# A change to a kernel

A Trainium2 kernel in Tile. Each change is traced through the code before it is run; then its result is given, and at the end why.

## The inputs

From the reference program:

~~~python
D_MODEL = 1024
BATCH = 1
SEQ = 1024
DEPTH = 1
D_MIX = D_MODEL
D_POOL = D_MIX // 2
D_SSM = D_MIX - D_POOL
POOL_WINDOWS = (2, 4, 8, 16)
N_POOL_GROUPS = len(POOL_WINDOWS)
POOL_GROUP = D_POOL // N_POOL_GROUPS
SSM_GROUP = 16
N_SSM_GROUPS = D_SSM // SSM_GROUP
SSM_STATE = 64
D_FF = -(-8 * D_MODEL // (3 * 256)) * 256
RMS_EPS = 1e-6
DT_MIN = 1e-3
DT_MAX = 1e-1
MLA_HEADS = 8
QK_NOPE_DIM = 64
QK_ROPE_DIM = 32
QK_HEAD_DIM = QK_NOPE_DIM + QK_ROPE_DIM
V_HEAD_DIM = 64
Q_LORA_RANK = 384
KV_LORA_RANK = 256
ROPE_THETA = 10000.0
Q_BLOCK = 128
RWKV_HEADS = 8
RWKV_HEAD_DIM = 64
RWKV_DIM = RWKV_HEADS * RWKV_HEAD_DIM
DECAY_LORA = 64
AAA_LORA = 64
GATE_LORA = 128
GN_EPS = RWKV_HEAD_DIM * 1e-5
MLA_COLS = Q_LORA_RANK + KV_LORA_RANK + QK_ROPE_DIM
RWKV_COLS = 3 * RWKV_DIM + DECAY_LORA + AAA_LORA + GATE_LORA
GATE_COLS = 2 * D_MODEL
IN_COLS = MLA_COLS + RWKV_COLS + GATE_COLS
D_FF_2 = 4 * D_MODEL
PLE_DIM = 256
_first_inputs = second_inputs
def setup_inputs(seed=0):
    out = dict(first_inputs(seed))
    for name, value in second_inputs(seed + 1).items():
        if name != "x":
            out[name + "_2"] = value
    return out
def setup_inputs(seed=0):
    import zlib
    import numpy as np
    out = dict(_drawn_inputs(seed))
    spreads = {}
    factors = {'lam_re': 8.0, 'b_glu': 3.994, 'g_ple_2': 4.704}
    for name, (base, spread) in spreads.items():
        noise = np.random.default_rng([zlib.crc32(name.encode()), seed]).standard_normal(out[name].shape)
        drawn = base * np.exp(spread * noise) if base else spread * noise
        out[name] = __import__('jax').numpy.asarray(drawn.astype(out[name].dtype))
    for name, factor in factors.items():
        out[name] = (out[name] * factor).astype(out[name].dtype)
    return out
~~~

## The kernel

This version passes the check below. Parts that the changes do not touch are left out, as marked.

~~~python
import math
from contextlib import ExitStack, contextmanager
import numpy as np
import concourse.bass as bass
import concourse.tile as tile
from concourse import mybir
F32 = mybir.dt.float32
F32R = mybir.dt.float32r
I32 = mybir.dt.int32
AF = mybir.ActivationFunctionType
ALU = mybir.AluOpType
PSUM = bass.MemoryType.PSUM
P = 128
T = 1024
D = 1024
H = 512
NK = D // P
FF1 = 22
FF2 = 32
EPS = 1e-6
TWO_PI = 2.0 * math.pi
MAGIC = 12582912.0
SIN_SCALE = 6.283185
# ... lines 24 to 26 left out
QK_SCALE = 96.0 ** -0.5
LN2_A = 0.693359375
LN2_B = math.log(2.0) - LN2_A
VECS = [
    ("norm_mix", 8), ("pool_scale", 4), ("b_glu", 4), ("norm_ffn", 8),
    ("g_mix_2", 8), ("g_q_a_2", 3), ("g_kv_a_2", 2), ("mu_rwkv_2", 14),
    ("w0_2", 4), ("a0_2", 4), ("k_k_2", 4), ("k_a_2", 4), ("r_k_2", 4),
    ("ln_x_w_2", 4), ("ln_x_b_2", 4), ("g_ffn_2", 8), ("g_ple_2", 8),
]
VOFF = {}
# ... lines 37 to 40 left out
NVEC = _o
class Kernel:
    def __init__(self, ctx, tc, a):
# ... lines 44 to 47 left out
        self.cp = ent(tc.tile_pool(name="cp", bufs=1))
        self.sp = ent(tc.tile_pool(name="sp", bufs=1))
        self.wp = ent(tc.tile_pool(name="wp", bufs=2))
        self.tp = ent(tc.tile_pool(name="tp", bufs=2))
        self.dp = ent(tc.tile_pool(name="dp", bufs=1, space=bass.MemoryType.DRAM))
        self.NS, self.SC = 38, 1040
        self.cst = self.cp.tile([P, a["cst"].shape[1]], F32, name="cst")
        self.vec = self.cp.tile([P, NVEC], F32, name="vec")
        self.ident = self.cst[:, 0:128]
    def nm(self, s):
        self.n += 1
        return f"{s}_{self.n}"
    def slot(self, name, dt=F32, cols=1024):
        t = self.sp.tile([P, self.SC], dt, tag="S", name=self.nm(name), bufs=self.NS)
        return t[:, :cols]
    def chain(self):
        return self.pp.tile([P, 512], F32, tag="chain", name=self.nm("chain"), bufs=2)
    @contextmanager
    def psum(self, nbig, nps):
        with self.tc.tile_pool(name=self.nm("pp"), bufs=1, space=PSUM) as self.pp:
            self.nbig, self.nps = nbig, nps
            yield
    def big(self):
        return self.pp.tile([P, 1024], F32, tag="big", name=self.nm("big"), bufs=self.nbig)
    def ps(self):
        return self.pp.tile([P, 512], F32, tag="ps", name=self.nm("ps"), bufs=self.nps)
    def halves(self, x):
        n = x.shape[1] // 2
        return x[:, 0:n], x[:, n:2 * n]
    def tiny(self, cols, dt=F32, tag=None, bufs=None):
        return self.tp.tile([P, cols], dt, tag=tag or f"t{cols}", name=self.nm("t"), bufs=bufs or (2 if cols > 32 or cols == 16 else 4))
    def col(self, name, i):
        o = VOFF[name] + i
        return self.vec[:, o:o + 1]
    def split(self, x, hi, lo, scale=None):
        nc = self.nc
        if scale is None:
            nc.scalar.copy(hi, x)
            nc.vector.tensor_tensor(lo, x, hi.bitcast(F32), ALU.subtract)
        else:
            nc.scalar.activation(hi, x, AF.Identity, scale=scale)
            nc.vector.scalar_tensor_tensor(lo, x, scale, hi.bitcast(F32), ALU.mult, ALU.subtract)
    def half_pair(self, name):
        t = self.slot(name, F32R)
        return t[:, 0:H], t[:, H:2 * H]
    def split_halves(self, x, name, scale=None):
        nc = self.nc
        out = [self.half_pair(name) for _ in range(2)]
        xs = [x[:, half * H:half * H + H] for half in range(2)]
        if scale is None:
            scale = 1.0
        for (hi, lo), xh in zip(out, xs):
            nc.scalar.activation(hi, xh, AF.Identity, scale=scale)
        for (hi, lo), xh in zip(out, xs):
            nc.vector.scalar_tensor_tensor(lo, xh, scale, hi.bitcast(F32), ALU.mult, ALU.subtract)
        return out
    def weights(self, src, keep=False, n=1024):
        raw = self.wp.tile([P, 1024], F32, tag="wr", name=self.nm("wr"), bufs=2)[:, :n]
        self.nc.sync.dma_start(raw, src)
        if keep:
            w = tuple(self.slot("wk", F32R)[:, :n] for _ in range(2))
        else:
            w = tuple(self.wp.tile([P, 1024], F32R, tag=t, name=self.nm(t), bufs=2)[:, :n] for t in ("wh", "wl"))
        self.split(raw, *w)
        return w
    def mm3(self, ps, w, x, start, stop):
        nc = self.nc
        nc.tensor.matmul(ps, lhsT=w[0], rhs=x[0], start=start, stop=False)
        nc.tensor.matmul(ps, lhsT=w[0], rhs=x[1], start=False, stop=False)
        nc.tensor.matmul(ps, lhsT=w[1], rhs=x[0], start=False, stop=stop)
    def rsqrt(self, ss, n, scale, eps):
        nc = self.nc
        v = self.tiny(n, tag=f"rv{n}")
        nc.vector.tensor_scalar(v, ss, scale, eps, ALU.mult, ALU.add)
        yi = self.tiny(n, I32, tag=f"rj{n}")
        nc.vector.tensor_scalar(yi, v.bitcast(I32), -0.5, 1597463007.0, ALU.mult, ALU.add)
        h = self.tiny(n, tag=f"rh{n}")
        nc.vector.tensor_scalar(h, v, -0.5, None, ALU.mult)
        y = yi.bitcast(F32)
        for _ in range(3):
            q = self.tiny(n, tag=f"rq{n}")
            if n == 1:
                nc.vector.scalar_tensor_tensor(q, y, h, y, ALU.mult, ALU.mult)
            else:
                nc.vector.tensor_tensor(q, y, h, ALU.mult)
                nc.vector.tensor_tensor(q, q, y, ALU.mult)
            y2 = self.tiny(n, tag=f"ry{n}")
            nc.vector.scalar_tensor_tensor(y2, q, 1.5, y, ALU.add, ALU.mult)
            y = y2
        return y
    def sumsq(self, tiles):
        nc = self.nc
        n = len(tiles)
        ss = self.tiny(n, tag=f"ss{n}")
        xs = []
        for i, x in enumerate(tiles):
            s = self.slot("xs")
            nc.scalar.activation(s, x, AF.Square, accum_out=ss[:, i:i + 1])
            xs.append(s)
        return ss, xs
    def scaled(self, tiles):
        ss, xs = self.sumsq(tiles)
        rs = self.rsqrt(ss, len(tiles), 1.0 / D, EPS)
        for i, x in enumerate(tiles):
            self.nc.vector.tensor_scalar(xs[i], x, rs[:, i:i + 1], None, ALU.mult)
        return xs
    def norm_t_half(self, xs, g, out):
        nc = self.nc
        n = 1 if self.nps else 2
        for k in range(0, NK, n):
            ps = (self.ps, self.chain)[k % 2]() if self.nps else self.big()
            for k2 in range(n):
                for i in range(4):
                    c = (4 * k2 + i) * P
                    nc.tensor.transpose(ps[:, c:c + P], xs[i][:, (k + k2) * P:(k + k2 + 1) * P], self.ident)
            banks = [(ps[:, k2 * H:k2 * H + H], *out[k + k2], self.col(g, k + k2)) for k2 in range(n)]
            for bank, hi, lo, c in banks:
                nc.scalar.activation(hi, bank, AF.Identity, scale=c)
            for bank, hi, lo, c in banks:
                nc.vector.scalar_tensor_tensor(lo, bank, c, hi.bitcast(F32), ALU.mult, ALU.subtract)
    def norm_t(self, res, g, groups=(3, 1), scaled=None):
        out = [[None, None] for _ in range(NK)]
        def norm_half(half):
            for k in range(NK):
                out[k][half] = self.half_pair("hn")
            if scaled:
                xs = scaled[4 * half:4 * half + 4]
            else:
                xs, t = [], 4 * half
                for n in groups:
                    xs += self.scaled(res[t:t + n])
                    t += n
            self.norm_t_half(xs, g, [o[half] for o in out])
        return out, norm_half
    def units_steps(self, ws, x, nk=NK, w_off=0):
        ps = [self.big() for _ in ws]
        for half in range(2):
            for p, w in zip(ps, ws):
                for k in range(nk):
                    wk = tuple(w_[:, w_off + k * P:w_off + (k + 1) * P] for w_ in w)
                    self.mm3(p[:, half * H:half * H + H], wk, x[k][half], k == 0, k == nk - 1)
            yield ps
    def units_t(self, ws, x, nk=NK, w_off=0):
        return list(self.units_steps(ws, x, nk, w_off))[-1]
    def norm_units(self, norm_half, x, ws):
        norm_half(0)
        if callable(ws):
            ws = ws()
        st = self.units_steps(ws, x)
        next(st)
        norm_half(1)
        return next(st)
    def unit_t(self, w, x, nk=NK, w_off=0):
        return self.units_t([w], x, nk, w_off)[0]
    def tok_matmul(self, x, w, evac):
        for t in range(8):
            ps = self.big()
            c = (t % 4) * P
            for n in range(2):
                sl = slice(n * H, n * H + H)
                for k in range(len(x)):
                    xk = tuple(v[:, c:c + P] for v in x[k][t // 4])
                    self.mm3(ps[:, sl], xk, tuple(v[:, sl] for v in w[k]), k == 0, k == len(x) - 1)
            evac(t, ps)
    def exp_small(self, x, n):
        nc = self.nc
        tt = lambda: self.tiny(n, tag=f"ex{n}")
        xc = tt()
        nc.vector.tensor_scalar(xc, x, -87.0, 87.0, ALU.max, ALU.min)
        k = tt()
        nc.vector.tensor_scalar(k, xc, 1.0 / math.log(2.0), MAGIC, ALU.mult, ALU.add)
        nc.vector.tensor_scalar(k, k, MAGIC, None, ALU.subtract)
        r = tt()
        nc.vector.scalar_tensor_tensor(r, k, -LN2_A, xc, ALU.mult, ALU.add)
# ... lines 222 to 231 left out
    def turns(self, out, phi, n):
        nc = self.nc
        k = self.tiny(n, tag=f"tk{n}")
        nc.vector.tensor_scalar(k, phi, 1.0 / TWO_PI, MAGIC, ALU.mult, ALU.add)
        nc.vector.tensor_scalar(k, k, MAGIC, None, ALU.subtract)
        nc.vector.scalar_tensor_tensor(out, k, -PI2_A, phi, ALU.mult, ALU.add)
        nc.vector.scalar_tensor_tensor(out, k, -PI2_B, out, ALU.mult, ALU.add)
        nc.vector.scalar_tensor_tensor(out, k, -PI2_C, out, ALU.mult, ALU.add)
        nc.vector.tensor_scalar(out, out, 1.0 / TWO_PI, None, ALU.mult)
        nc.vector.tensor_scalar(out, out, 0.5, -0.5, ALU.min, ALU.max)
    def cmul(self, o_r, o_i, a, b, shape):
        nc = self.nc
        t = self.slot("cm", cols=shape[0] * shape[1])
        t = t.rearrange("p (j g) -> p j g", j=shape[0])
        nc.vector.tensor_tensor(o_r, a[0], b[0], ALU.mult)
        nc.vector.tensor_tensor(t, a[1], b[1], ALU.mult)
        nc.vector.tensor_tensor(o_r, o_r, t, ALU.subtract)
        nc.vector.tensor_tensor(o_i, a[0], b[1], ALU.mult)
        t2 = self.slot("cm", cols=shape[0] * shape[1])
        t2 = t2.rearrange("p (j g) -> p j g", j=shape[0])
        nc.vector.tensor_tensor(t2, a[1], b[0], ALU.mult)
        nc.vector.tensor_tensor(o_i, o_i, t2, ALU.add)
    def ssm_params(self):
        nc, a = self.nc, self.a
        G = 32
# ... lines 257 to 261 left out
        s0, s1 = self.slot("ssm_p", cols=1040), self.slot("ssm_p", cols=1040)
        used = [0, 0]
        def take(i, n):
            used[i] += n * G
            return (s0, s1)[i][:, used[i] - n * G:used[i]]
        prm = take(1, 3)
        nc.scalar.dma_start(prm, a["ssm_s"])
        dsk = self.tp.tile([16, G], F32, tag="dsk", name="dsk", bufs=1)
# ... lines 270 to 281 left out
        nc.scalar.activation(sn, tn, AF.Sin, scale=SIN_SCALE)
        nc.scalar.activation(cs, ta, AF.Sin, scale=-SIN_SCALE, bias=self.cst[:, 259:260])
        v3 = lambda q: q.rearrange("p (j g) -> p j g", g=G)
        pr, pi, prs = (v3(take(0, 9)) for _ in range(3))
# ... lines 286 to 300 left out
        for o, p1, p2, op in ((cr, (nr, lr), (ni, li), ALU.add), (ci, (ni, lr), (nr, li), ALU.subtract)):
# ... lines 302 to 327 left out
        for o, x0, x1, t0, t1, op in ((w, self.xb, self.yb, self.mr, self.mi, ALU.add),
                                      (ca, self.xc, self.yc, self.prs[:, 1:9], self.pi[:, 1:9], ALU.subtract)):
# ... lines 330 to 334 left out
        c2, s2 = ang, tmp
# ... lines 336 to 339 left out
        nc.scalar.activation(s2, ang, AF.Sin, scale=self.cst[:, 258:259])
        nc.scalar.activation(ang, ang, AF.Abs)
        nc.scalar.activation(c2, c2, AF.Sin, scale=-SIN_SCALE, bias=self.cst[:, 259:260])
# ... lines 343 to 345 left out
        w, ca, c2, s2 = maps
# ... lines 347 to 372 left out
        ca, cas, bct, tt, c2, s2 = prep
# ... lines 374 to 376 left out
        pa, pb = self.big(), self.big()
# ... lines 378 to 387 left out
        st = vb
# ... lines 389 to 399 left out
        ca, cas, bct, tt, c2, s2 = prep
        ut, q1, q2 = states
        ysb = self.slot("ysb").rearrange("p (g c) -> p g c", c=128)
        py = self.big()
# ... lines 404 to 410 left out
    def ssm_fin(self, ysb):
        nc = self.nc
        pt = self.big()
        for j in range(8):
            nc.tensor.transpose(pt[:, j * P:(j + 1) * P], ysb[:, j, :], self.ident)
        yt = self.slot("yt")
        nc.scalar.activation(yt.rearrange("p (c j) -> p c j", j=8), pt.rearrange("p (j c) -> p c j", j=8), AF.Gelu_apprx_tanh)
        return yt, self.split_halves(yt, "yg")
    def ssm_inputs(self, ps, b):
        nc = self.nc
        z = self.zo()
        nc.scalar.copy(z.rearrange("p (j c) -> p j c", j=8), ps.rearrange("p (c j) -> p j c", j=8))
        nc.sync.dma_start(self.usd[b], z)
    def ssm_load(self, b):
        nc = self.nc
        ut = self.slot("ut").rearrange("p (g c) -> p g c", g=8)
        src = self.usd[b].rearrange("(g h) (j c) -> j h g c", h=16, j=8)
        for j in range(8):
            (nc.sync, nc.scalar)[j % 2].dma_start(ut[112 - 16 * j:128 - 16 * j], src[j])
        return ut
    def pool_diff(self, gi, pu):
        nc = self.nc
        w = 2 << gi
# ... lines 434 to 449 left out
    def pool_out(self, gi, d):
        nc = self.nc
        ps = self.big()
        for half in range(2):
            sl = slice(half * H, half * H + H)
            nc.tensor.matmul(ps[:, sl], lhsT=self.wpl[:, gi * P:(gi + 1) * P], rhs=d[:, sl], start=True, stop=True)
        return self.split_halves(ps, "mx", scale=self.col("pool_scale", gi))
    def part_resid(self, mix, w_rows, src, dst):
        nc = self.nc
        for n in range(2):
            sl = slice(n * H, n * H + H)
            w = []
            for k in range(len(mix)):
                raw = self.wp.tile([P, 1024], F32, tag="wr", name=self.nm("wr"), bufs=2)[:, 0:H]
                nc.sync.dma_start(raw, w_rows[k * P:(k + 1) * P, sl])
                w.append(self.half_pair("wk"))
                self.split(raw, *w[-1])
            if n == 0:
                yield
            for t in range(8):
                c = (t % 4) * P
                ps = self.big()[:, 0:H]
                for k in range(len(mix)):
                    self.mm3(ps, tuple(v[:, c:c + P] for v in mix[k][t // 4]), w[k], k == 0, k == len(mix) - 1)
                r = self.slot("r")[:, 0:H]
                nc.scalar.dma_start(r, src[t * P:(t + 1) * P, sl])
                nc.vector.tensor_tensor(r, r, ps, ALU.add)
                nc.sync.dma_start(dst[t * P:(t + 1) * P, sl], r)
                if t % 2:
                    yield
    def block1_mixer(self):
        nc, a = self.nc, self.a
        xs = [self.slot("x") for _ in range(8)]
        for i in range(4):
            (nc.sync, nc.scalar)[i % 2].dma_start(xs[i], a["x"][i * P:(i + 1) * P, :])
        nc.sync.dma_start(self.ident, a["cst"][:, 0:P])
        nc.scalar.dma_start(self.vec, a["vec"])
        xv, norm_half = self.norm_t(xs, "norm_mix", (1, 1, 1, 1))
        pool_w = lambda gi: self.weights(a["w_in_pool"][gi])
        def first_weights():
            w = [pool_w(0), pool_w(1)]
            for i in range(4, 8):
                (nc.sync, nc.scalar)[i % 2].dma_start(xs[i], a["x"][i * P:(i + 1) * P, :])
            nc.scalar.dma_start(self.cst[:, P:], a["cst"][:, P:])
            return w
        pu = self.norm_units(norm_half, xv, first_weights)
        self.wpl = self.slot("wpl")
        nc.scalar.dma_start(self.wpl[:, 0:H], a["w_pool"])
        d = [self.pool_diff(gi, pu[gi]) for gi in range(2)]
        self.ssm_params()
        mix = []
        for gi in (2, 3):
            pu = self.unit_t(pool_w(gi), xv)
            mix.append(self.pool_out(gi - 2, d[gi - 2]))
            d.append(self.pool_diff(gi, pu))
        self.usd = self.dp.tile([4, P, T], F32, name="usd")
        for b in range(4):
            self.ssm_inputs(self.unit_t(self.weights(a["w_in_ssm"][b]), xv), b)
            if b == 0:
                maps = self.ssm_maps(0)
            elif b < 3:
                mix.append(self.pool_out(b + 1, d[b + 1]))
        prep, st, yts, ut = [None] * 4, [None] * 4, [], [None] * 4
        ut[0] = self.ssm_load(0)
        r1 = self.dp.tile([T, D], F32, name="r1")
        fill = self.part_resid(mix, a["w_out"], a["x"], r1)
        next(fill)
        prep[0] = self.ssm_taps(0, maps)
        maps = self.ssm_maps(1)
        next(fill)
        st[0] = self.ssm_states(0, prep[0], ut[0])
        fin = None
        for b in range(4):
            if b < 3:
                ut[b + 1] = self.ssm_load(b + 1)
                prep[b + 1] = self.ssm_taps(b + 1, maps)
            if b < 2:
                maps = self.ssm_maps(b + 2)
            next(fill)
            if fin:
                yts.append(self.ssm_fin(fin))
            fin = self.ssm_out(b, prep[b], st[b])
            if b < 3:
                st[b + 1] = self.ssm_states(b + 1, prep[b + 1], ut[b + 1])
        yts.append(self.ssm_fin(fin))
        for _ in fill:
            pass
        return r1, yts
    def glu(self, yts):
        nc, a = self.nc, self.a
        out = []
        for b2 in range(2):
            wu = self.weights(a["w_glu"][b2])
            for i in range(2):
                b = 2 * b2 + i
                pg = self.unit_t(wu, [y[1] for y in yts], nk=4, w_off=i * H)
                g = self.slot("glu")
                nc.scalar.activation(g, pg, AF.Sigmoid, bias=self.col("b_glu", b))
                nc.vector.tensor_tensor(g, g, yts[b][0], ALU.mult)
                out.append(self.split_halves(g, "mx"))
        return out
    def row_blocks(self, w, k0, n=4):
        return [self.weights(w[(k0 + k) * P:(k0 + k + 1) * P, :], keep=True) for k in range(n)]
    def resid_matmul(self, mix, w, res):
        nc = self.nc
        self.tok_matmul(mix, w, lambda t, ps: nc.vector.tensor_tensor(res[t], ps, res[t], ALU.add))
    def load_res(self, src):
        res = [self.slot(f"r{t}") for t in range(8)]
        for t in range(8):
            self.nc.sync.dma_start(res[t], src[t * P:(t + 1) * P, :])
        return res
    def ffn(self, res, g, chunks, up, act, w_down, last=lambda: None):
        nc = self.nc
        hn, norm_half = self.norm_t(res, g)
        nu = len(up)
        ws = [self.weights(up[i % nu][i // nu], keep=i > 1) for i in range(3)]
        first = self.norm_units(norm_half, hn, ws[0:2])
        f, ws = 0, ws[2:]
        for nch in chunks:
            acts, wd = [], []
            for _ in range(nch):
                if first:
                    ps, first = first[:nu], first[nu:]
                else:
                    ps = [self.unit_t(ws.pop() if ws else self.weights(u[f]), hn) for u in up]
                acts.append(act(*ps))
                wd.append(self.weights(w_down[f * P:(f + 1) * P, :], keep=True))
                f += 1
            def evac(t, ps):
                nc.vector.tensor_tensor(res[t], ps, res[t], ALU.add)
                if t == 3 and f == sum(chunks):
                    last()
            self.tok_matmul(acts, wd, evac)
    def swiglu(self, pg, pu):
        nc = self.nc
        s = self.zo()
        nc.scalar.activation(s, pg, AF.Silu)
        nc.vector.tensor_tensor(s, s, pu, ALU.mult)
        return self.split_halves(s, "a")
    def relu2(self, ps):
        nc = self.nc
        s = self.zo()
        nc.scalar.activation(s, ps, AF.Relu)
        nc.vector.tensor_tensor(s, s, s, ALU.mult)
        return self.split_halves(s, "a")
    def zo(self, cols=T):
        return self.wp.tile([P, T + 1], F32, tag="zo", name=self.nm("zo"), bufs=2)[:, 0:cols]
    def block1(self, x2):
        nc, a = self.nc, self.a
        r1, yts = self.block1_mixer()
        w = self.row_blocks(a["w_out"], 4)
        mix = self.glu(yts)
        res = self.load_res(r1)
        self.resid_matmul(mix, w, res)
        self.ffn(res, "norm_ffn", (3, 3, 3, 3, 3, 3, 4), (a["w_gate"], a["w_up"]), self.swiglu, a["w_down"], self.ple_inputs)
        g = self.slot("gb")
        nc.sync.dma_start(g, a["norm_final"].to_broadcast([P, D]))
        def scaled(ts):
            n = len(ts)
            ss, xs = self.sumsq([res[t] for t in ts])
            ss2 = self.tiny(n, tag=f"ssg{n}")
            for i, t in enumerate(ts):
                nc.vector.tensor_tensor(res[t], res[t], g, ALU.mult)
                nc.scalar.activation(xs[i], res[t], AF.Square, accum_out=ss2[:, i:i + 1])
            rs = self.rsqrt(ss, n, 1.0 / D, EPS)
            nc.vector.tensor_tensor(ss2, ss2, rs, ALU.mult)
            nc.vector.tensor_tensor(ss2, ss2, rs, ALU.mult)
            rs2 = self.rsqrt(ss2, n, 1.0 / D, EPS)
            for i, t in enumerate(ts):
                nc.vector.tensor_scalar(res[t], res[t], rs[:, i:i + 1], None, ALU.mult)
                nc.sync.dma_start(x2[t * P:(t + 1) * P, :], res[t])
                nc.vector.tensor_scalar(xs[i], res[t], rs2[:, i:i + 1], None, ALU.mult)
            return xs
        xs = []
        for t in (0, 4):
            xs += scaled(range(t, t + 3)) + scaled((t + 3,))
        self.ple_proj()
        return self.norm_t(None, "g_mix_2", scaled=xs)
    def rope_tables(self):
        nc, a = self.nc, self.a
        pos_i = self.sp.tile([P, self.SC], I32, tag="S", name=self.nm("pos"), bufs=self.NS)[:, :T]
        nc.sync.dma_start(pos_i, a["positions"].to_broadcast([P, T]))
        pos = self.slot("posf")
        nc.vector.tensor_copy(pos, pos_i)
        out = []
        for i in range(2):
            c = 348 + 3 * i
            ang, k = self.slot("ang"), self.slot("angk")
            nc.vector.tensor_scalar(ang, pos, self.cst[:, 347:348], None, ALU.mult)
            nc.vector.tensor_scalar(k, ang, 1.0 / TWO_PI, self.cst[:, c:c + 1], ALU.mult, ALU.add)
            nc.vector.tensor_scalar(k, k, MAGIC, MAGIC, ALU.add, ALU.subtract)
            for m in (PI2_A, PI2_B, PI2_C):
                nc.vector.scalar_tensor_tensor(ang, k, -m, ang, ALU.mult, ALU.add)
            nc.vector.tensor_scalar(ang, ang, self.cst[:, c + 1:c + 2], 3.1415925, ALU.add, ALU.min)
            nc.vector.tensor_scalar(ang, ang, -3.1415925, None, ALU.max)
            nc.scalar.activation(ang, ang, AF.Sin, scale=self.cst[:, c + 2:c + 3])
            out.append(ang)
        return out
    def latents(self, cl, rs, rt):
        nc = self.nc
        tiles = []
        for o, n, g in self.LATENTS:
            tiles.append([])
            for i in range(n):
                c = self.slot("c")
                nc.sync.dma_start(c, cl[o + i])
                tiles[-1].append(self.split_halves(c, "cl", scale=self.col(g, i)))
        rows = []
        for j in range(2):
            pb = self.big()
            for t in range(8):
                k = 8 * j + t
                nc.tensor.matmul(pb[:, t * P:(t + 1) * P], lhsT=self.ident[0:16, k:k + 1].to_broadcast([16, P]), rhs=rt, start=True, stop=True)
            r = self.slot("rb")
            if j == 0:
                nc.scalar.activation(r, pb, AF.Identity, scale=QK_SCALE)
            else:
                nc.vector.tensor_copy(r, pb)
            rows.append(r)
        return *tiles, rs[:, 8:16], *rows
    def heads(self, hp, out, psum, cq, ckv, kpe, cs, rq, rk):
        nc, a = self.nc, self.a
        halves = (slice(0, H), slice(H, 2 * H))
        def product(w, x, half):
            ps = psum()
            for k in range(len(x)):
                self.mm3(ps, tuple(w_[:, k * P:(k + 1) * P] for w_ in w), x[k][half], k == 0, k == len(x) - 1)
            return ps
        rows = (slice(0, 64), slice(64, 128))
        ks, qs = [self.slot("kh") for _ in range(2)], [self.slot("qh") for _ in range(2)]
        out.extend((qs, ks))
        w = self.weights(a["w_uk"][hp], n=256)
        for half, s in enumerate(halves):
            pk = product(w, ckv, half)
            for e in range(2):
                n0, p0 = rows[e], rows[1 - e]
                nc.vector.tensor_tensor(ks[e][n0, s], pk[n0], rk[n0, s], ALU.mult)
                nc.gpsimd.tensor_copy(ks[e][p0, s], kpe[p0, s])
            yield
        for e in range(2):
            n0, p0 = rows[e], rows[1 - e]
            w = self.weights(a["w_uq"][2 * hp + e], n=384)
            for half, s in enumerate(halves):
                pq = product(w, cq, half)
                nc.vector.tensor_tensor(qs[e][n0, s], pq[n0], rq[n0, s], ALU.mult)
                nc.vector.tensor_tensor(qs[e][p0, s], pq[p0], cs[p0, s], ALU.mult)
                yield
    def attention(self, cq, ckv, rv, rq, rk):
        nc, a = self.nc, self.a
# ... lines 699 to 701 left out
        nc.vector.tensor_tensor(cs, cs, rq, ALU.mult)
        wv = self.weights(a["w_uv"])
        v = [self.slot("v") for _ in range(4)]
        for t in range(8):
            ps = self.ps()
            for k in range(2):
                self.mm3(ps, tuple(x[:, (t % 4) * P:(t % 4 + 1) * P] for x in ckv[k][t // 4]), tuple(x[:, k * H:k * H + H] for x in wv), k == 0, k == 1)
            nc.scalar.activation(v[t // 2][:, (t % 2) * H:(t % 2) * H + H], ps, AF.Identity, scale=rv[:, t:t + 1])
        out = [[None, None] for _ in range(4)]
        qk = [[] for _ in range(4)]
        made = [self.heads(hp, qk[hp], self.chain if hp else self.ps, cq, ckv, kpe, cs, rq, rk) for hp in range(4)]
        for _ in made[0]:
# ... lines 714 to 766 left out
        def advance(n_scores, n_values):
            if len(probs) > n_scores:
                it, p = probs.pop(0)
                ready.append((it, transposed(*it, p)))
            if len(ready) > n_values:
                it, pts = ready.pop(0)
                values(*it, pts)
# ... lines 774 to 782 left out
    def rope_keys(self, hn, w):
        nc, a = self.nc, self.a
        cs, kcs = self.rope_tables()
        pk = self.unit_t(w, hn)
        kpe, t = self.slot("kpe"), self.slot("kpt")
        nc.vector.tensor_tensor(kpe[64:128], pk[0:64], kcs[0:64], ALU.mult)
        nc.vector.tensor_tensor(t[64:128], pk[64:128], kcs[64:128], ALU.mult)
        nc.vector.tensor_tensor(kpe[64:128], kpe[64:128], t[64:128], ALU.add)
        self.rope = self.dp.tile([2, P, T], F32, name="rope")
        nc.sync.dma_start(self.rope[0, 0:64], kpe[64:128])
        nc.sync.dma_start(self.rope[0, 64:128], kpe[64:128])
        nc.sync.dma_start(self.rope[1], cs)
    def rwkv_z(self, norm_half, hn):
        nc, a = self.nc, self.a
        self.zr = self.dp.tile([24, P, T], F32, name="zr")
        omu = self.cp.tile([P, 14], F32, name="omu")
        nc.vector.tensor_scalar(omu, self.vec[:, VOFF["mu_rwkv_2"]:VOFF["mu_rwkv_2"] + 14], -1.0, 1.0, ALU.mult, ALU.add)
        ws = [self.weights(a["w_rwkv"][u]) for u in range(2)]
        w_kpe = self.weights(a["w_kpe"], keep=True)
        first = self.norm_units(norm_half, hn, ws)
        def shift(u, ps, z):
            m = self.zo(1 + T)
            nc.vector.memset(m[:, 0:1], 0.0)
            nc.scalar.activation(m[:, 1:], ps, AF.Identity, scale=self.col("mu_rwkv_2", u))
            nc.vector.scalar_tensor_tensor(z, ps, omu[:, u:u + 1], m[:, 0:T], ALU.mult, ALU.add)
# ... lines 808 to 817 left out
        wl = self.weights(a["w_lora"], keep=True)
# ... lines 819 to 832 left out
        def project(u0):
            for u in range(u0, u0 + 4):
                z = self.zo()
                shift(u, self.unit_t(self.weights(a["w_rwkv"][u]), hn), z)
                nc.sync.dma_start(self.zr[u - 2], z)
# ... lines 838 to 843 left out
    def rwkv(self, hn):
        nc, a = self.nc, self.a
        self.dg = self.dp.tile([4, 2, 2, 2, 2, 4, 32, 32], F32, name="dg_wkv")
        self.t11 = self.dp.tile([4, 2, 2, 2, 4, 32, 32], F32, name="t11_wkv")
        self.ybd = self.dp.tile([4, P, T], F32, name="ybd")
        self.oka = self.cp.tile([P, 4], F32, name="oka")
        nc.vector.tensor_scalar(self.oka, self.vec[:, VOFF["k_a_2"]:VOFF["k_a_2"] + 4], -1.0, 1.0, ALU.mult, ALU.add)
        self.rmask = self.cp.tile([P, 256], F32, name="rmask")
        nc.gpsimd.memset(self.rmask, 1.0)
        nc.gpsimd.memset(self.rmask[:, 0:256:64], 0.0)
        s = self.cp.tile([P, 4, 64], F32, name="wkv_s0")
# ... lines 855 to 857 left out
        live = [[] for _ in range(4)]
# ... lines 859 to 878 left out
    def per_pt(self, out, x, func, scale=1.0, bias=0.0):
        for pt in range(4):
            kw = dict(scale=scale(pt) if callable(scale) else scale, bias=bias(pt) if callable(bias) else bias)
            self.nc.scalar.activation(out[:, pt, :], x(pt), func, **kw)
    def head_sum(self, x):
        out = []
        for i in range(2):
            ps = self.ps()
            self.nc.tensor.matmul(ps, lhsT=self.cst[:, 488:616], rhs=x[:, i * H:i * H + H], start=True, stop=True)
            out.append(ps)
        return out
    def head_rnorm(self, x, scale, bias, floor):
        nc = self.nc
        ps = self.ps()
        for pt in range(4):
            nc.tensor.matmul(ps[32 * pt:32 * pt + 32, 0:256], lhsT=self.cst[:, 872:904], rhs=x[:, pt, :], start=True, stop=True)
        n = self.tp.tile([P, 256], F32, tag="rn", name=self.nm("rn"), bufs=2)
# ... lines 896 to 906 left out
    def wkv_load(self, tb, i, name):
        x = self.slot(name)
        self.nc.sync.dma_start(x.rearrange("p (a t) -> p a t", a=4),
                               self.zr[4 * i:4 * i + 4, :, 256 * tb:256 * tb + 256].rearrange("a p t -> p a t"))
        return x
    def wkv_prep(self, tb, live):
        nc, a = self.nc, self.a
        KAPPA = math.exp(-0.5)
        p4 = lambda x: x.rearrange("p (a t) -> p a t", a=4)
        pc = lambda x: x.rearrange("p (a c t) -> p a c t", a=4, c=4)
# ... lines 917 to 924 left out
        nc.scalar.activation(pi, cum, AF.Exp, scale=KAPPA)
# ... lines 926 to 930 left out
        for i, ps in enumerate(self.head_rnorm(p4(sq), 1.0, 0.0, 1e-12)):
# ... lines 932 to 946 left out
        dp = self.tp.tile([P, 4, 4], F32, tag="dP", name=self.nm("dP"), bufs=2)
# ... lines 948 to 958 left out
        for i, ps in enumerate(self.head_sum(r)):
            nc.vector.tensor_tensor(bv[:, i * H:i * H + H], ps, v[:, i * H:i * H + H], ALU.mult)
        at, bt, uv = [], [], []
# ... lines 962 to 965 left out
        for c2 in range(2):
# ... lines 967 to 996 left out
    def wkv_inverse(self, tb, live):
        nc = self.nc
        ar, at, bt, uv, bv, dp = live
# ... lines 1000 to 1005 left out
        pr = [(q, r, 64 * q + 32 * r) for q in range(2) for r in range(2)]
# ... lines 1007 to 1009 left out
        tmp = self.tp.tile([P, 144], F32, tag="wt3", name=self.nm("wt3"), bufs=1)
# ... lines 1011 to 1047 left out
    def wkv_chain(self, live):
        nc = self.nc
        ar, at, bt, uv, bv, dp, y = live
        ev, od = slice(0, 64), slice(64, 128)
        brow = (od, ev)
        pc = lambda x: x.rearrange("p (a c t) -> p a c t", a=4, c=4)
        hs = [(pt, e) for pt in range(4) for e in range(2)]
        half = (ev, od)
        for c in range(4):
# ... lines 1057 to 1063 left out
            xs = self.tp.tile([P, 256], F32, tag="xs", name=self.nm("xs"), bufs=2)
# ... lines 1065 to 1079 left out
            st = self.tp.tile([P, 4, 64], F32, tag="wst", name=self.nm("wst"), bufs=2)
# ... lines 1081 to 1092 left out
        for i, ps in enumerate(self.head_rnorm(p4(sq), 1.0 / 64, self.cst[:, 345:346], 0.0)):
# ... lines 1094 to 1098 left out
    LATENTS = ((0, 3, "g_q_a_2"), (3, 2, "g_kv_a_2"))
    def projections(self, hn):
        nc, a = self.nc, self.a
        cl = self.dp.tile([5, P, T], F32, name="cl")
        ss = self.tiny(16, tag="ss16", bufs=1)
        for j, (o, n, g) in enumerate(self.LATENTS):
            for i in range(n):
# ... lines 1106 to 1113 left out
                if i == 0:
                    nc.vector.tensor_copy(s, ps[:, 0:8])
                else:
                    nc.vector.tensor_tensor(s, s, ps[:, 0:8], ALU.add)
        rs = self.rsqrt(ss, 16, 1.0, EPS)
        self.gd = self.dp.tile([16, P, T], F32, name="gd")
        for u in range(16):
            ps = self.unit_t(self.weights(a["w_gates"][u]), hn)
            g = self.zo()
            nc.scalar.activation(g, ps, AF.Sigmoid)
            nc.sync.dma_start(self.gd[u], g)
            if u == 3:
                ps = self.big()
                nc.tensor.transpose(ps[0:16, 0:P], rs, self.ident)
                rt = self.tp.tile([16, P], F32, tag="rst", name=self.nm("rst"), bufs=1)
                nc.scalar.copy(rt, ps[0:16, 0:P])
        return cl, rs, rt
    def branch(self, w, x, g0, other=None, step=lambda i: None):
        nc, a = self.nc, self.a
        out = []
        for i in range(8):
            step(i)
            if i % 2 == 0:
                wu = self.weights(a[w][i // 2])
            ps = self.unit_t(wu, x, nk=4, w_off=(i % 2) * H)
            g = self.slot("g")
            nc.sync.dma_start(g, self.gd[g0 + i])
            nc.vector.tensor_tensor(g, g, ps, ALU.mult)
            if other is not None:
                nc.vector.tensor_tensor(g, g, other[i], ALU.add)
                g = self.split_halves(g, "mx")
            out.append(g)
        return out
    def load_yb(self):
        yh = []
        for i in range(4):
            y = self.slot("yb")
            self.nc.sync.dma_start(y, self.ybd[i])
            yh.append(self.split_halves(y, "yb"))
        return yh
    def ple_inputs(self):
        nc, a = self.nc, self.a
        pt = [[self.half_pair("pt") for _ in range(2)] for _ in range(2)]
        for half in range(2):
            p = self.slot("p").rearrange("q (i c) -> q i c", i=4)
            nc.sync.dma_start(p, a["p"][half * H:half * H + H, :].rearrange("(i q) c -> q i c", q=P))
            for k in range(2):
                ps = self.big()[:, 0:H]
                for i in range(4):
                    nc.tensor.transpose(ps[:, i * P:(i + 1) * P], p[:, i, k * P:(k + 1) * P], self.ident)
                self.split(ps, *pt[k][half])
        self.ple_pw = pt, [self.weights(a["w_ple_proj"][k * P:(k + 1) * P, :], keep=True) for k in range(2)]
    def ple_proj(self):
        nc, a = self.nc, self.a
        self.pj = self.dp.tile([T, D], F32, name="pj")
        def evac(t, ps):
            o = self.slot("pj")
            nc.scalar.copy(o, ps)
            nc.sync.dma_start(self.pj[t * P:(t + 1) * P, :], o)
        self.tok_matmul(*self.ple_pw, evac)
    def ple(self, res, g_final, emit):
        nc, a = self.nc, self.a
        ss = [self.tiny(2, tag="sp", bufs=8) for _ in range(8)]
        hn, norm_half = self.norm_t(res, "g_ple_2")
        norm_half(0)
        for n in range(2):
            sl = slice(n * H, n * H + H)
            wg = [self.weights(a["w_ple_gate"][n, k], keep=n or k > 1) for k in range(4)]
            for t in range(8):
                if n == 0 and t == 4:
                    norm_half(1)
                pj = self.slot("pj")[:, 0:H]
                nc.sync.dma_start(pj, self.pj[t * P:(t + 1) * P, sl])
                ps = self.big()[:, 0:H]
                c = (t % 4) * P
                for k in range(NK):
                    self.mm3(ps, tuple(v[:, c:c + P] for v in hn[k][t // 4]), tuple(v[:, (k % 2) * H:(k % 2) * H + H] for v in wg[k // 2]), k == 0, k == NK - 1)
                g = self.zo(H)
                nc.scalar.activation(g, ps, AF.Sigmoid)
                nc.vector.tensor_tensor(g, g, pj, ALU.mult)
                r = res[t][:, sl]
                nc.vector.tensor_tensor(r, r, g, ALU.add)
                nc.scalar.activation(g, r, AF.Square, accum_out=ss[t][:, n:n + 1])
                if n == 0:
                    continue
                v = self.tiny(1, tag="spv")
                nc.vector.tensor_tensor(v, ss[t][:, 0:1], ss[t][:, 1:2], ALU.add)
                rs = self.rsqrt(v, 1, 1.0 / D, EPS)
                for n2 in range(2):
                    s2 = slice(n2 * H, n2 * H + H)
                    nc.vector.scalar_tensor_tensor(res[t][:, s2], res[t][:, s2], rs, g_final[:, s2], ALU.mult, ALU.mult)
                    emit(t, s2, res[t][:, s2])
    def block2(self, ot, x2, emit):
        a = self.a
        mix = self.branch("w_o_mla", ot, 0)
        w = []
        def step(i):
            if i == 7:
                w.extend(self.row_blocks(a["w_out_2"], 0, 1))
        mix = self.branch("w_o_rwkv", self.load_yb(), 8, mix, step)
        w += self.row_blocks(a["w_out_2"], 1, 3)
        res = self.load_res(x2)
        self.resid_matmul(mix[0:4], w, res)
        self.resid_matmul(mix[4:8], self.row_blocks(a["w_out_2"], 4), res)
        self.ffn(res, "g_ffn_2", (3,) * 10 + (2,), (a["w_ffn_up"],), self.relu2, a["w_ffn_down"])
        g = self.slot("gb")
        self.nc.sync.dma_start(g, a["g_final_2"].to_broadcast([P, D]))
        self.ple(res, g, emit)
def main(ctx, tc, a, out):
    k = Kernel(ctx, tc, a)
    x2 = k.dp.tile([T, D], F32, name="x2")
    with k.psum(4, 0):
        hn, norm_half = k.block1(x2)
    with k.psum(2, 2):
        k.rwkv_z(norm_half, hn)
        ot = k.rwkv(hn)
    with k.psum(4, 0):
        k.block2(ot, x2, lambda t, cols, x: tc.nc.sync.dma_start(out[t * P:(t + 1) * P, cols], x))
def layout(i):
    f = {k: np.asarray(v) for k, v in i.items()}
    for k in f:
        if f[k].shape[0] == 1 and k not in ("positions_2",):
            f[k] = f[k][0]
    f["mu_rwkv_2"] = np.concatenate([f["mu_rwkv_2"][1536:1792], f["mu_rwkv_2"][0:1536]])
    f["r_k_2"] = f["r_k_2"].reshape(512)
    o = {}
    o["vec"] = np.concatenate([f[n].reshape(c, P).T for n, c in VECS], axis=1)
    o["cst"] = constants()
    o["x"] = f["x"]
    def units(w, n=1):
        k, c = w.shape
        t = w.reshape(k // P, P, c // P, P).transpose(2, 1, 0, 3)
        t = t.reshape(c // P // n, n, P, k).transpose(0, 2, 1, 3)
        return t.reshape(c // P // n, P, n * k)
    w_in = f["w_in"]
    o["w_in_pool"] = units(w_in[:, :512])
    o["w_in_ssm"] = units(w_in[:, 512:])
    o["w_pool"] = f["w_pool"].transpose(1, 0, 2).reshape(P, 512)
    lam = [np.concatenate([f[n].T] * 2, axis=0) for n in ("lam_re", "lam_im")]
    o["ssm_s"] = np.concatenate(lam + [np.broadcast_to(f["log_dt"], (P, 32))], axis=1)
    br, bi = (f[n].transpose(1, 0, 2).reshape(64, 512) for n in ("b_re", "b_im"))
    cr, ci = (f[n].transpose(2, 0, 1).reshape(64, 512) for n in ("c_re", "c_im"))
    st = lambda p, q: np.concatenate([p, q], axis=0)
    o["ssm_m"] = np.stack([np.concatenate([st(br, bi), st(bi, br)], axis=1),
                           np.concatenate([st(cr, ci), st(ci, cr)], axis=1)])
    o["dsk"] = f["d_skip"].T
    o["w_glu"] = units(f["w_glu"], 2)
    o["w_out"] = f["w_out"]
    o["w_gate"] = units(f["w_gate"])
    o["w_up"] = units(f["w_up"])
    o["w_down"] = f["w_down"]
    o["norm_final"] = f["norm_final"].reshape(1, D)
    w = f["w_in_2"]
# ... lines 1267 to 1287 left out
    o["w_out_2"] = f["w_out_2"]
    o["w_ffn_up"] = units(f["w_ffn_up_2"])
    o["w_ffn_down"] = f["w_ffn_down_2"]
    o["w_ple_gate"] = f["w_ple_gate_2"].reshape(4, 2, P, 2, H).transpose(3, 0, 2, 1, 4).reshape(2, 4, P, 1024)
    o["w_ple_proj"] = f["w_ple_proj_2"]
# ... lines 1293 to 1327 left out
def kernel(**inputs):
# ... lines 1329 to 1332 left out
    for name, v in layout(inputs).items():
        arrays[f"in_{name}_dram"] = v
        args[name] = nc.dram_tensor(f"in_{name}_dram", v.shape, mybir.dt.from_np(v.dtype), kind="ExternalInput").ap()
    out = nc.dram_tensor("out_0_dram", (T, D), F32, kind="ExternalOutput").ap()
# ... lines 1337 to 1341 left out
~~~

## The check

Each version is built for the chip and then run in the instruction-level simulator with its race detector on. The run must end, and the outputs must be finite and agree with the reference within bounds. A version can fail by a data race, a semaphore race, a deadlock, NaN or inf, wrong values, a read of memory that it has not written, or a refusal by the build. The simulator fills memory that was never written with NaN and refuses most reads of bytes that still belong to an earlier tile. Tile gives a tile its slot at its first write; tiles of one tag take their slots in the order in which the code first writes them, while other ready work may be reordered; a deadlock over slots is found when the kernel is built.

## Change 1, to the kernel above

~~~diff
--- before.py
+++ after.py
@@ -110,11 +110,11 @@
             w = tuple(self.wp.tile([P, 1024], F32R, tag=t, name=self.nm(t), bufs=2)[:, :n] for t in ("wh", "wl"))
         self.split(raw, *w)
         return w
-    def mm3(self, ps, w, x, start, stop):
-        nc = self.nc
-        nc.tensor.matmul(ps, lhsT=w[0], rhs=x[0], start=start, stop=False)
-        nc.tensor.matmul(ps, lhsT=w[0], rhs=x[1], start=False, stop=False)
-        nc.tensor.matmul(ps, lhsT=w[1], rhs=x[0], start=False, stop=stop)
+    def mm3(self, ps, w, x, start, stop, **kw):
+        nc = self.nc
+        nc.tensor.matmul(ps, lhsT=w[0], rhs=x[0], start=start, stop=False, **kw)
+        nc.tensor.matmul(ps, lhsT=w[0], rhs=x[1], start=False, stop=False, **kw)
+        nc.tensor.matmul(ps, lhsT=w[1], rhs=x[0], start=False, stop=stop, **kw)
     def rsqrt(self, ss, n, scale, eps):
         nc = self.nc
         v = self.tiny(n, tag=f"rv{n}")
@@ -558,40 +558,141 @@
         for t in range(8):
             self.nc.sync.dma_start(res[t], src[t * P:(t + 1) * P, :])
         return res
-    def ffn(self, res, g, chunks, up, act, w_down, last=lambda: None):
-        nc = self.nc
-        hn, norm_half = self.norm_t(res, g)
-        nu = len(up)
-        ws = [self.weights(up[i % nu][i // nu], keep=i > 1) for i in range(3)]
-        first = self.norm_units(norm_half, hn, ws[0:2])
-        f, ws = 0, ws[2:]
+    def norm_blocks(self, res, g, groups=(3, 1)):
+        nc = self.nc
+        x = {n: [None] * 4 for n in ("B11", "B21", "B22", "T1", "T2", "T3", "T4")}
+        plain = [None] * 4
+        def norm_half(half):
+            xs, t = [], 4 * half
+            for n in groups:
+                xs += self.scaled(res[t:t + n])
+                t += n
+            for k in range(4):
+                ps = self.big()
+                for j in range(2):
+                    for i in range(4):
+                        c = (4 * j + i) * P
+                        nc.tensor.transpose(ps[:, c:c + P], xs[i][:, (k + 4 * j) * P:(k + 4 * j + 1) * P], self.ident)
+                p1, p2 = self.halves(ps)
+                g1, g2 = self.col(g, k), self.col(g, k + 4)
+                if half == 0:
+                    plain[k] = self.slot("bf")
+                    for n, p, c, f in (("B11", p1, g1, plain[k][:, 0:H]), ("B21", p2, g2, plain[k][:, H:2 * H])):
+                        x[n][k] = hi, lo = self.half_pair("hn")
+                        nc.scalar.activation(hi, p, AF.Identity, scale=c)
+                        nc.vector.tensor_scalar(f, p, c, None, ALU.mult)
+                        nc.gpsimd.tensor_tensor(lo, f, hi.bitcast(F32), ALU.subtract)
+                    continue
+                b12 = self.zo()[:, 0:H]
+                t12, t34 = self.slot("tf"), self.slot("tf")
+                t1, t2, t3, t4 = *self.halves(t12), *self.halves(t34)
+                nc.scalar.activation(b12, p1, AF.Identity, scale=g1)
+                nc.gpsimd.tensor_tensor(t1, b12, plain[k][:, 0:H], ALU.subtract)
+                x["B22"][k] = hi, lo = self.half_pair("hn")
+                nc.scalar.activation(hi, p2, AF.Identity, scale=g2)
+                nc.vector.scalar_tensor_tensor(lo, p2, g2, hi.bitcast(F32), ALU.mult, ALU.subtract)
+                nc.vector.scalar_tensor_tensor(t3, p2, g2, b12, ALU.mult, ALU.subtract)
+                nc.vector.scalar_tensor_tensor(t2, p2, g2, t1, ALU.mult, ALU.subtract)
+                nc.gpsimd.tensor_tensor(t4, plain[k][:, H:2 * H], t2, ALU.subtract)
+                for t, names in ((t12, ("T1", "T2")), (t34, ("T3", "T4"))):
+                    hi, lo = self.slot("hn", F32R), self.slot("hn", F32R)
+                    self.split(t, hi, lo)
+                    for n, h, l in zip(names, self.halves(hi), self.halves(lo)):
+                        x[n][k] = h, l
+        return x, norm_half
+    def pair_weights(self, src):
+        nc = self.nc
+        raw = [self.wp.tile([P, 1024], F32, tag="wr", name=self.nm("wr"), bufs=2) for _ in range(2)]
+        for r, s in zip(raw, src):
+            nc.sync.dma_start(r, s)
+        a11, a12, a21, a22 = *self.halves(raw[0]), *self.halves(raw[1])
+        s12, s34 = (self.wp.tile([P, 1024], F32, tag=t, name=self.nm("ws"), bufs=2) for t in ("wh", "wl"))
+        s1, s2, s3, s4 = *self.halves(s12), *self.halves(s34)
+        nc.gpsimd.tensor_tensor(s1, a21, a22, ALU.add)
+        nc.gpsimd.tensor_tensor(s2, s1, a11, ALU.subtract)
+        nc.gpsimd.tensor_tensor(s3, a11, a21, ALU.subtract)
+        nc.gpsimd.tensor_tensor(s4, a12, s2, ALU.subtract)
+        w = {}
+        for x, names in ((raw[0], ("A11", "A12")), (s12, ("S1", "S2")), (s34, ("S3", "S4"))):
+            hi, lo = self.slot("wc", F32R), self.slot("wc", F32R)
+            self.split(x, hi, lo)
+            for n, h, l in zip(names, self.halves(hi), self.halves(lo)):
+                w[n] = h, l
+        w["A22"] = self.half_pair("wc")
+        self.split(a22, *w["A22"])
+        return w
+    def pair_steps(self, w, x, c1, c2):
+        nc = self.nc
+        def product(ps, a, b, start):
+            for k in range(4):
+                self.mm3(ps, tuple(v[:, k * P:(k + 1) * P] for v in w[a]), x[b][k], start and k == 0, k == 3, skip_group_check=True)
+        (pa, pb), (pc, pd) = (self.halves(self.big()) for _ in range(2))
+        p1, p5 = self.halves(self.slot("pr"))
+        u2, u3 = self.halves(self.slot("pr"))
+        product(pa, "A11", "B11", True)
+        nc.scalar.copy(p1, pa)
+        product(pb, "A12", "B21", True)
+        nc.vector.tensor_tensor(c1[:, 0:H], pb, p1, ALU.add)
+        yield
+        product(pc, "S1", "T1", True)
+        nc.scalar.copy(p5, pc)
+        product(pa, "S2", "T2", False)
+        nc.scalar.copy(u2, pa)
+        product(pd, "S3", "T3", True)
+        nc.vector.tensor_tensor(u3, pd, u2, ALU.add)
+        product(pc, "S4", "B22", False)
+        nc.vector.tensor_tensor(c1[:, H:2 * H], pc, u2, ALU.add)
+        nc.gpsimd.tensor_tensor(c2[:, H:2 * H], u3, p5, ALU.add)
+        product(pd, "A22", "T4", False)
+        nc.vector.tensor_tensor(c2[:, 0:H], pd, u2, ALU.add)
+        yield
+    def ffn(self, res, g, nf, chunks, up, act, w_down, last=lambda: None):
+        nc = self.nc
+        rd = self.dp.tile([T, D], F32, name=self.nm("rd"))
+        hd = self.dp.tile([nf, P, T], F32, name=self.nm("hd"))
+        for t in range(8):
+            nc.sync.dma_start(rd[t * P:(t + 1) * P, :], res[t])
+        x, norm_half = self.norm_blocks(res, g)
+        norm_half(0)
+        for j in range(0, nf, 2):
+            steps, outs = [], []
+            for i, u in enumerate(up):
+                w = self.pair_weights((u[j], u[j + 1]))
+                c = [self.zo() if i == 0 else self.slot("cu") for _ in range(2)]
+                outs.append(c)
+                steps.append(self.pair_steps(w, x, *c))
+                if j == 0:
+                    next(steps[i])
+                else:
+                    list(steps[i])
+            if j == 0:
+                norm_half(1)
+                for st in steps:
+                    list(st)
+            for i in range(2):
+                act(*(c[i] for c in outs))
+                nc.sync.dma_start(hd[j + i], outs[0][i])
+        res = self.load_res(rd)
+        f = 0
         for nch in chunks:
             acts, wd = [], []
             for _ in range(nch):
-                if first:
-                    ps, first = first[:nu], first[nu:]
-                else:
-                    ps = [self.unit_t(ws.pop() if ws else self.weights(u[f]), hn) for u in up]
-                acts.append(act(*ps))
+                h = self.weights(hd[f], keep=True)
+                acts.append([tuple(v[:, half * H:half * H + H] for v in h) for half in range(2)])
                 wd.append(self.weights(w_down[f * P:(f + 1) * P, :], keep=True))
                 f += 1
             def evac(t, ps):
                 nc.vector.tensor_tensor(res[t], ps, res[t], ALU.add)
-                if t == 3 and f == sum(chunks):
+                if t == 3 and f == nf:
                     last()
             self.tok_matmul(acts, wd, evac)
-    def swiglu(self, pg, pu):
-        nc = self.nc
-        s = self.zo()
-        nc.scalar.activation(s, pg, AF.Silu)
-        nc.vector.tensor_tensor(s, s, pu, ALU.mult)
-        return self.split_halves(s, "a")
-    def relu2(self, ps):
-        nc = self.nc
-        s = self.zo()
-        nc.scalar.activation(s, ps, AF.Relu)
-        nc.vector.tensor_tensor(s, s, s, ALU.mult)
-        return self.split_halves(s, "a")
+        return res
+    def swiglu(self, g, u):
+        nc = self.nc
+        nc.scalar.activation(g, g, AF.Silu)
+        nc.vector.tensor_tensor(g, g, u, ALU.mult)
+    def relu2(self, h):
+        self.nc.vector.scalar_tensor_tensor(h, h, 0.0, h, ALU.max, ALU.mult)
     def zo(self, cols=T):
         return self.wp.tile([P, T + 1], F32, tag="zo", name=self.nm("zo"), bufs=2)[:, 0:cols]
     def block1(self, x2):
@@ -601,7 +702,7 @@
         mix = self.glu(yts)
         res = self.load_res(r1)
         self.resid_matmul(mix, w, res)
-        self.ffn(res, "norm_ffn", (3, 3, 3, 3, 3, 3, 4), (a["w_gate"], a["w_up"]), self.swiglu, a["w_down"], self.ple_inputs)
+        res = self.ffn(res, "norm_ffn", FF1, (1,) + (3,) * 7, (a["w_gate"], a["w_up"]), self.swiglu, a["w_down"], self.ple_inputs)
         g = self.slot("gb")
         nc.sync.dma_start(g, a["norm_final"].to_broadcast([P, D]))
         def scaled(ts):
@@ -1215,7 +1316,7 @@
         res = self.load_res(x2)
         self.resid_matmul(mix[0:4], w, res)
         self.resid_matmul(mix[4:8], self.row_blocks(a["w_out_2"], 4), res)
-        self.ffn(res, "g_ffn_2", (3,) * 10 + (2,), (a["w_ffn_up"],), self.relu2, a["w_ffn_down"])
+        res = self.ffn(res, "g_ffn_2", FF2, (2,) + (3,) * 10, (a["w_ffn_up"],), self.relu2, a["w_ffn_down"])
         g = self.slot("gb")
         self.nc.sync.dma_start(g, a["g_final_2"].to_broadcast([P, D]))
         self.ple(res, g, emit)
~~~

### Trace

1. Hunks in order.
   - `mm3` gains `**kw`, passed to its three matmuls.
   - `norm_blocks` replaces `norm_t` inside the FFN. It uses PSUM tag "big", tag "zo" (2 slots) and tag "S" under the names bf, hn and tf.
   - `pair_weights` uses "wr", "wh", "wl" (2 slots each) and "S" under the name wc.
   - `pair_steps` uses two "big" tiles, two "S" tiles named pr, and writes `c1` and `c2`.
   - `ffn` adds DRAM tiles `rd` and `hd`, reloads `res`, and returns it.
   - `swiglu` and `relu2` work in place. Both callers pass `nf` and take the returned `res`. `self.NS` stays 38.

2. Is the seven-product algebra right? `pa` first holds A11·B11, copied to `p1`. S2·T2 is then added with `start=False`, so `u2` is P1+P6. `pc` holds S1·T1, copied to `p5`, and then adds S4·B22. `pd` holds S3·T3, read into `u3`, and then adds A22·T4. With T4 = B21 − T2, `pd + u2` gives the lower-left block and `u3 + p5` the lower-right. The signs agree with S2 = S1 − A11, S4 = A12 − S2 and T2 = B22 − T1. The algebra closes.

3. Do the resumed accumulations keep their bits? A big tile is [128,1024] fp32, 4 KiB, so `pa` and `pb` are separate 2 KiB banks, as are `pc` and `pd`. The Trainium skill's PSUM page says that `first_mm` clears a whole bank in the written quadrants and that a matmul without it adds where the bit is set. Between the two products of `pa`, the only other start is in `pb`'s bank. `nc.scalar.copy(p1, pa)` only reads. Tile orders the read before the later matmul. Closed.

4. Are the new operands legal? Every added GpSimd call names SBUF operands: `f`, `hi`, `b12`, `plain`, `t2`, raw halves, `u3`, `p5`. Each Vector call has one PSUM tensor at most, such as `scalar_tensor_tensor(t2, p2, g2, t1, ...)`, where `g2` is a pointer scalar in `vec`. Closed for these lines.

5. Can "big" (4 slots) jam for j = 0 in block 1? Two `next(steps[i])` calls write only the first tile of each pair. The `pc/pd` tiles get no slot before their first write. Two slots are held and `norm_half(1)` turns over the other two. Its k=2 and k=3 transposes can run once k=0 and k=1 are read out. This tag alone does not jam.

6. Can "zo" (2 slots) jam there? `c1` of the gate unit is written and held; `c2` is first written in the second phase. `b12` turns over the one free slot, its readers ending inside each k. Closed. "wr", "wh" and "wl" are read out by the splits inside `pair_weights`, so those turn over too.

7. Tag "S", 38 slots, after `norm_half(0)` in block 1. B11 and B21 are each one `half_pair` slot per k: 8. `plain` holds 4. `res[4:8]` holds 4. The first half's `xs` can go after their transposes. B11 and B21 are read again for every later j, and `plain` is read by `norm_half(1)`, so neither leaves.

8. j = 0, gate and up. Each `pair_weights` writes 7 slots: three (hi, lo) pairs and A22. The first phase reads `product(pa, "A11", ...)` and `product(pb, "A12", ...)`, so that pair's 2 slots go. The remaining 5 (S1/S2 hi and lo, S3/S4 hi and lo, A22) are read only after the `yield`. Two units hold 10. Each unit's `p1` shares a slot with the later `p5`: 2 held. The up unit's `c1` is a `slot("cu")`: 1 held.
   Total before `norm_half(1)`: 8 + 4 + 4 + 10 + 2 + 1 = 29.

9. `norm_half(1)`, with groups (3,1). Three `xs` make 32, then three `res` go; one more `xs` comes and the last `res` goes. Back to 29, with 4 of them `xs`.

10. One trip of k, from base b. t12 gives b+1, B22 b+2, t34 b+3. `plain[k]` goes after `t4`: b+2. T1/T2 hi and lo give b+4, t12 goes: b+3. T3/T4 hi and lo give b+5, t34 goes: b+4. So each trip keeps 5 new hn slots and returns one.
    - k=0: 29 to 33, peak 34.
    - k=1: 33 to 37, peak 38, exactly full.

11. Does k=2 jam at base 37, needing 38 and 39? The k=2 and k=3 transposes need only "big" slots, which k=0 and k=1 have returned. They may be reordered ahead, and then the four `xs` go: base 33. k=2 ends at 37, peak 38. So k=2 does not jam on the most favourable order.

12. k=3, base 37: hn 8 + 15 = 23, `plain[3]` 1, wc 10, pr 2, cu 1. `t1` takes t12's slot: 38. `x["B22"][k] = hi, lo = self.half_pair("hn")` needs a 39th, and t34 a 40th, before `t4` can free `plain[3]`.

13. Can anything return a slot first?
    - t12 waits for its split, and `t2` shares it. The T1/T2 hi and lo tiles are first written after B22 and t34 in tag order.
    - The wc slots wait for the second phase. That opens with `product(pc, "S1", "T1", True)`, whose k loop reads `x["T1"][3]`, not yet written. S3 and A22 come later still.
    - The pr slots wait for `p5`, a copy of that same product. The cu slot waits for `c1[:, H:2 * H]`, later again.
    - The 23 hn slots are read by the second phase and by j = 2, 4 and on.

    Nothing is left to free. An independent count agrees: after the fourth k the finished set would be 28 hn + 10 wc + 2 pr + 1 cu = 41, above 38, and the second phase needs T1 of all four k.

14. Does the later code fit? For j > 0, 28 hn + 7 wc + 2 pr is 37 in the gate unit, and the wc slots go as products end. Block 2 has one unit, so its j=0 set is 28 + 5 + 1 = 34. The shortage belongs to block 1's two interleaved units. Reload order is sound: `hd` and `rd` are written in the code before `self.weights(hd[f], ...)` and `load_res(rd)`. The chunks sum to 1 + 21 = 22 and 2 + 30 = 32, matching FF1 and FF2.

15. Weighing: the algebra, PSUM groups, operand rules and small tags hold on the printed lines. Some functions are partly left out, but any extra "S" tile still live would only tighten the count. The certain fault is the slot cycle at k=3 of block 1's second norm half: B22 waits for a slot whose holders wait for products that need T1 of k=3. It holds on every order, and the scheduler should find it while building. The forecast is a deadlock over tag "S".

Verdict before the run: it deadlocks (chance of passing: 4 in 100).

### Result

The version deadlocked.

~~~text
DeadlockException: Deadlock detected!
Tile wr_557_3079 (needed by I-3081, InstDMACopy from kernel.py::607) is waiting for a slot of tag 'wr' of pool 'wp' (bufs=2); all of that tag's slots are held by wr_540_2956, wr_541_2957.
Tile big_477_2624 (needed by I-2884, InstMatmult from kernel.py::115) is waiting for a slot of tag 'big' of pool 'pp_1' (bufs=4); all of that tag's slots are held by big_459_2566, big_460_2567, big_476_2623, big_531_2790.
Tile hn_535_2804 (needed by I-2805, InstActivation from kernel.py::592) is waiting for a slot of tag 'S' of pool 'sp' (bufs=38); all of that tag's slots are held by bf_443_2530, cu_474_2621, hn_432_2477, hn_433_2481, hn_436_2495, hn_437_2499, hn_440_2513, hn_441_2517, hn_444_2531, hn_445_2535, hn_508_2720, hn_509_2726, hn_510_2727, hn_511_2730, hn_512_2731, hn_517_2748, hn_518_2754, hn_519_2755, hn_520_2758, hn_521_2759, hn_526_2776, hn_527_2782, hn_528_2783, hn_529_2786, hn_530_2787, pr_461_2568, pr_478_2625, tf_533_2800, wc_452_2553, wc_453_2554, wc_454_2557, wc_455_2558, wc_456_2561, wc_469 [cut]
If the tiles on a line above must be live at the same time, raise bufs= for their tag or give some of them another tag.
  line 1438, in kernel: with tile.TileContext(nc) as tc, ExitStack() as ctx:
~~~

## Trying a fix

Steps 12 and 13 already found this fault. `hn_535` is the `half_pair` for B22 at k=3. The `S` line's printed holders include `tf_533`, `bf_443`, `cu_474`, `pr_461` and `pr_478`; its wc names are cut from `wc_469` on. The `wr` and `big` lines have their own holders.

~~~diff
--- before.py
+++ after.py
@@ -656,18 +656,14 @@
         norm_half(0)
         for j in range(0, nf, 2):
-            steps, outs = [], []
+            outs = []
             for i, u in enumerate(up):
                 w = self.pair_weights((u[j], u[j + 1]))
                 c = [self.zo() if i == 0 else self.slot("cu") for _ in range(2)]
                 outs.append(c)
-                steps.append(self.pair_steps(w, x, *c))
-                if j == 0:
-                    next(steps[i])
-                else:
-                    list(steps[i])
-            if j == 0:
-                norm_half(1)
-                for st in steps:
-                    list(st)
+                st = self.pair_steps(w, x, *c)
+                if j == 0 and i == 0:
+                    next(st)
+                    norm_half(1)
+                list(st)
             for i in range(2):
                 act(*(c[i] for c in outs))
~~~

Only the gate unit now spans `norm_half(1)`: five wc and one pr instead of ten, two and a cu. The base at k=3 falls from 37 to 30, peaking near 32. Afterwards 28 hn, five wc and two pr make 35. The up unit starts at 28 + 7 + 1 = 36, and its first wc pair leaves before `c1` is written. The main remaining risk is a hidden fault in later code, or rounding in the seven-product sums. Chance of passing: 77 in 100.

The patched version passed the check.

The run confirms that the slot cycle is gone and that no second fault stops the check; the patched version was not run on a chip. The patch cures the fault. It gives up the up unit's first phase ahead of `norm_half(1)`. "peaking near 32" is false: by step 10's count, a base of 30 peaks at 35, still below 38.

## Why change 1 failed

The rule comes from the check's statement: tiles of one tag are first written in code order, so a full tag whose holders all wait for later first writes stops the build. Before the change, `norm_units` also ran two units across the norm, but their split weights lay in `wh` and `wl` and their partial results in PSUM, so they held no slot of `S`.

On a chip. The build stops while the instructions are being ordered, so no program exists and nothing reaches a chip.

The trace in hindsight. Steps 7 to 13 reached the real cause; step 12 decided it, with 23 + 1 + 10 + 2 + 1 = 37 and t12 as the 38th.

Step 3 is false in "the only other start is in `pb`'s bank". Between the two `pa` products, `product(pc, "S1", "T1", True)` also starts, and at j = 0 the second-half transposes and products of the other unit come between as well. None of them is in `pa`'s bank, so the step's conclusion holds.

The first result settled the `S` count only. The patched version left the algebra, the PSUM groups and the operands as they were and passed, which bears out steps 2 to 4 in their conclusions.

To carry over. When a change starts work before a step that allocates from the same tag, count per trip the tiles whose last reader comes after that step. Include operands prepared early, and where the tag is full, check that some holder can be released before the next first write.
